# A change to a kernel

A Trainium2 kernel in raw Bass. Each change is traced through the code before it is run; then its result is given, and at the end why.

## The inputs

From the reference program:

~~~python
D_MODEL = 1024
BATCH = 1
SEQ = 1024
DEPTH = 2
MLA_HEADS = 4
MLA_Q_LORA = 256
MLA_KV_LORA = 128
MLA_NOPE = 64
MLA_ROPE = 32
MLA_V = 64
ROPE_THETA = 10000.0
LRU_WIDTH = 256
LRU_BLOCKS = 4
LRU_BLOCK_W = LRU_WIDTH // LRU_BLOCKS
CONV_WIDTH = 4
LRU_C = 8.0
SB_HEADS = 4
SB_HD = 64
HG_HEADS = 4
HG_DK = 64
HG_DV = 64
HG_CHUNK = 64
Q_BLOCK = 128
GROUP_W = MLA_HEADS * MLA_V
D_MIX = MLA_HEADS * MLA_V + LRU_WIDTH + SB_HEADS * SB_HD + HG_HEADS * HG_DV
FFN_HIDDEN = -(-8 * D_MODEL // (3 * 256)) * 256
NORM_EPS = 1e-6
MASK_VALUE = -1e30
LB_FLOOR = 1e-30
IN_WIDTHS = (MLA_Q_LORA, MLA_KV_LORA, MLA_ROPE,
             LRU_WIDTH, LRU_WIDTH,
             SB_HEADS * SB_HD, SB_HEADS * SB_HD, SB_HEADS * SB_HD,
             HG_HEADS * HG_DK, HG_HEADS * HG_DK, HG_HEADS * HG_DV, HG_HEADS * HG_DV)
D_IN = sum(IN_WIDTHS)
kernel_name = 'hybrid_parallel_mla_rglru_stickbreak_hgrn2'
~~~

The reference program's inputs, by name, type and shape:

~~~text
x: float32 [1, 1024, 1024]
positions: int32 [1, 1024]
ln1_g: float32 [2, 1024]
w_in: float32 [2, 1024, 2720]
mla_q_norm_g: float32 [2, 256]
mla_w_uq: float32 [2, 256, 384]
mla_kv_norm_g: float32 [2, 128]
mla_w_ukv: float32 [2, 128, 512]
lru_conv_w: float32 [2, 4, 256]
lru_conv_b: float32 [2, 256]
lru_w_a: float32 [2, 4, 64, 64]
lru_b_a: float32 [2, 256]
lru_w_x: float32 [2, 4, 64, 64]
lru_b_x: float32 [2, 256]
lru_lambda: float32 [2, 256]
hgrn_lb_logits: float32 [2, 256]
hgrn_norm_g: float32 [2, 256]
group_norm_g: float32 [2, 3, 256]
w_out: float32 [2, 1024, 1024]
ln2_g: float32 [2, 1024]
w_ffn_gate: float32 [2, 1024, 2816]
w_ffn_up: float32 [2, 1024, 2816]
w_ffn_down: float32 [2, 2816, 1024]
final_norm_g: float32 [1024]
~~~

## The kernel

This version passes the check below. Parts that the changes do not touch are left out, as marked.

~~~python
import math
import numpy as np
import concourse.bass as bass
from concourse import mybir
from contextlib import ExitStack
F32 = mybir.dt.float32
F32R = mybir.dt.float32r
I32 = mybir.dt.int32
U8 = mybir.dt.uint8
ACT = mybir.ActivationFunctionType
ALU = mybir.AluOpType
AX = mybir.AxisListType
P = 128
D = 1024
S = 1024
# ... lines 16 to 20 left out
Q_LORA, KV_LORA, NOPE, ROPE, HD = 256, 128, 64, 32, 64
# ... lines 22 to 24 left out
LRU_C = 8.0
# ... lines 26 to 28 left out
NCH = S // P
LEVELS = 7
D_IN = 2720
C_CQ, C_CKV, C_ROPE, C_X, C_GATE = 0, 256, 384, 416, 672
C_SBQ, C_SBK, C_SBV = 928, 1184, 1440
C_HQ, C_HF, C_HI, C_HG = 1696, 1952, 2208, 2464
MLA_SCALE = (NOPE + ROPE) ** -0.5
SB_SCALE = HD ** -0.5
LN_FLOOR = 2.0 ** -60
LN_SCALE = 1e15
# ... lines 39 to 52 stand in the diff
    with ctx:
        base = (nc.sbuf_base + 31) // 32 * 32
        cursor = [base]
        def fixed(name, shape, dtype=F32):
            size = math.prod(shape[1:]) * (1 if dtype == U8 else 4)
            t = nc.alloc_sbuf_tensor_at(name, shape, dtype, offset=cursor[0])
            cursor[0] += (size + 31) // 32 * 32
            return t
        CO = fixed("constants", [P, K_N])
# ... lines 62 to 68 stand in the diff
        WA = fixed("w_a_blocks", [P, P])
        WX = fixed("w_x_blocks", [P, P])
        RT = fixed("rope", [P, S])
        raw = [fixed(f"w_raw{i}", [P, 1024]) for i in range(2)]
        whi = [fixed(f"w_hi{i}", [P, 1024], F32R) for i in range(2)]
        wlo = [fixed(f"w_lo{i}", [P, 1024], F32R) for i in range(2)]
        NM = fixed("mla_neg_max", [P, 2, 2])
        RSUM = fixed("mla_row_sum", [P, 4, 2])
        GMS = fixed("group_mean_sq", [P, 2, TT])
        RS = fixed("rs", [P, S])
# ... lines 79 to 85 left out
        def at_r(name, kb, shape, dtype=F32):
            return nc.alloc_sbuf_tensor_at(name, shape, dtype, offset=R0 + kb * KB)
# ... lines 88 to 90 left out
        YC = at_r("y_c", 24, [P, TT, GROUP_W])
        h = at_r("h", 32, [P, KT, S])
        ps = ctx.enter_context(nc.psum_tensor("ps", [P, 8, HALF], F32))
        def pair(p, rows=slice(0, P)):
            return ps[rows, 2 * p:2 * p + 2, :]
        def wide(ap):
            return ap.rearrange("p (b n) -> p b n", b=2)
# ... lines 98 to 100 left out
        def sem(name):
            s = ctx.enter_context(nc.semaphore(name))
            names.append(s)
            return s
# ... lines 105 to 108 left out
        raw_loaded = sems("raw_loaded", 2)
        hi_split = sem("hi_split")
        slot_split = sem("slot_split")
        proj_done = sem("proj_done")
        bank_free = sems("pair_free", 4)
        small_loaded = sem("small_loaded")
# ... lines 115 to 120 left out
        dve_step = sem("dve_step")
# ... lines 122 to 124 left out
        def load_slot(sp, n, parts):
            if n >= 4:
                sp.wait_ge(slot_split, n - 3)
            for dst, src in parts:
                sp.dma_start(dst, src).then_inc(raw_loaded[n % 2], 16)
        def split_slot(pool, n, dmas, jobs, width=1024):
            i = n % 2
            pool.wait_ge(raw_loaded[i], 16 * dmas)
            if jobs:
                pool.wait_ge(proj_done, jobs)
            nc.gpsimd.tensor_tensor(whi[i][:, 0:width], raw[i][:, 0:width], ones[:, 0:1].broadcast_to([P, width]),
                                    ALU.mult).then_inc(hi_split, 1)
            pool.wait_ge(hi_split, n - 1)
            nc.gpsimd.tensor_tensor(wlo[i][:, 0:width], raw[i][:, 0:width],
                                    whi[i][:, 0:width].bitcast(F32),
                                    ALU.subtract).then_inc(slot_split, 1)
# ... lines 141 to 158 left out
        def project_slot(pe, n, job, p, before_k=None, order=None):
            if n >= 2:
                pe.wait_ge(slot_split, n - 1)
            last = product(pe, 2 * p, slot_lhs(n), u_rhs, KT, before_k, order)
            if job is not None:
                last.then_inc(proj_done, 1)
        def norm_sems(name):
            return tuple(sem(f"{name}_{part}") for part in ("sq", "acc", "hi", "lo"))
        def norm_act(act, F, m, SQ, hi, gain):
# ... lines 168 to 170 left out
            nc.scalar.activation(SQ[m % 2][:, :], h[:, m, :], ACT.Square).then_inc(sq, 1)
            nc.scalar.activation(hi, h[:, m, :], ACT.Copy, scale=gain).then_inc(hi_done, 1)
        def norm_pool(pool, F, m, SQ, ACC):
# ... lines 174 to 179 left out
            nc.gpsimd.tensor_tensor(ACC[:, :], SQ[0][:, :] if m == 1 else ACC[:, :], SQ[m % 2][:, :],
                                    ALU.add).then_inc(acc, 1)
# ... lines 182 to 192 left out
        def norm_rs(act, p, read):
            nc.scalar.activation(wide(RS[:, :]), pair(p), ACT.Ln, scale=1.0 / D,
                                 bias=eps[:, 0:1]).then_inc(read[0], 1)
            act.wait_ge(*read)
            nc.scalar.activation(RS[:, :], RS[:, :], ACT.Exp, scale=-0.5).then_inc(rstd_ready, 1)
        def ln1(m):
            return vecs[:, V_LN1 + m:V_LN1 + m + 1]
        def load_bd_slots(sp, row0):
            for n, c in enumerate((C_HF, C_HQ)):
                src = w_in[row0:row0 + D, c:c + P].rearrange("(k p) c -> p k c", p=P)
                sp.dma_start(raw[n][:, :].rearrange("p (k c) -> p k c", c=P), src).then_inc(raw_loaded[n], 16)
        XIN = [at_u(f"x_in{i}", 32 + 4 * i, [P, D]) for i in range(TT)]
        XSQ = [at_u(f"x_sq{i}", 4 * i, [P, D]) for i in range(2)]
        RD = at_r("rs_diagonal", 64, [P, TT, P])
# ... lines 207 to 212 stand in the diff
        RK = at_r("turns", 88, [64, S])
        x_loaded = sems("x_loaded", TT)
# ... lines 215 to 219 left out
        pos_done = sem("pos_done")
        norm0 = norm_sems("norm0")
# ... lines 222 to 233 stand in the diff
                    sp.dma_start(XIN[t][:, :], x[t * P:(t + 1) * P, :]).then_inc(x_loaded[t], 16)
                    if t == 1:
# ... lines 236 to 241 left out
            def _(pool):
# ... lines 243 to 245 left out
                for n in range(2):
                    split_slot(pool, n + 2, 1, 0)
            @block.vector
            def _(dve):
# ... lines 250 to 256 stand in the diff
                def step(ins):
                    nonlocal n
                    n += 1
                    ins.then_inc(lb_step, 1)
                    dve.wait_ge(lb_step, n)
                w = lambda i, a=0, b=2: LW[:, i, a:b]
                step(nc.vector.tensor_tensor(w(1), w(0), w(0, 2, 4), ALU.max))
                step(nc.vector.tensor_tensor(w(2), w(0), w(1), ALU.subtract))
                step(nc.vector.tensor_tensor(w(2, 2, 4), w(0, 2, 4), w(1), ALU.subtract))
# ... lines 266 to 287 left out
                def turn(ins):
                    nonlocal r
                    r += 1
                    ins.then_inc(rope_step, 1)
                    dve.wait_ge(rope_step, r)
                dve.wait_ge(pos_done, 1)
                turn(nc.vector.tensor_scalar(wide(AN[:, :]), pair(2, slice(0, 64)), CO[0:64, K_FREQ:K_FREQ + 1],
                                             None, ALU.mult))
                turn(nc.vector.tensor_scalar(RK[:, :], AN[:, :], 1.0 / (2 * math.pi), ROUND, ALU.mult, ALU.add))
                turn(nc.vector.tensor_scalar(RK[:, :], RK[:, :], ROUND, None, ALU.subtract))
# ... lines 298 to 303 stand in the diff
                    ident.rearrange("p (o c) -> p o c", o=1).broadcast_to([P, TT, P]), ALU.mult).then_inc(rs_diag, 1)
# ... lines 305 to 307 left out
                turn(nc.vector.tensor_scalar(RT[32:64, :], RT[32:64, :], CO[32:64, K_SIGN:K_SIGN + 1], None,
# ... lines 309 to 314 stand in the diff
                act.wait_ge(lb_step, 15)
                nc.scalar.activation(LW[:, 7:10, :], LW[:, 7:10, :], ACT.Ln).then_inc(ready0, 1)
                for t in range(TT):
# ... lines 318 to 320 left out
                    nc.scalar.activation(XSQ[t % 2][:, :], XIN[t][:, :], ACT.Square,
                                         accum_out=XMS[:, t:t + 1]).then_inc(x_sq, 1)
                    act.wait_ge(proj_done, t + 1)
                    nc.scalar.activation(
                        h[:, :, t * P:(t + 1) * P],
                        pair(t % 2).rearrange("p b (k t) -> p (b k) t", t=P), ACT.Copy).then_inc(h_written, 1)
                act.wait_ge(x_sq, TT)
                nc.scalar.activation(XMS[:, :], XMS[:, :], ACT.Ln, scale=1.0 / D, bias=eps[:, 0:1]).then_inc(x_rs, 1)
                act.wait_ge(x_rs, 1)
                nc.scalar.activation(XMS[:, :], XMS[:, :], ACT.Exp, scale=-0.5).then_inc(x_rs, 1)
                act.wait_ge(h_written, TT)
                for m in range(KT):
                    nc.scalar.activation(uhi[:, m, :], h[:, m, :], ACT.Copy, scale=ln1(m)).then_inc(norm0[2], 1)
                act.wait_ge(ms_done, 1)
                nc.scalar.activation(wide(RS[:, :]), pair(3), ACT.Copy).then_inc(rs_part, 1)
                act.wait_ge(rope_step, 7)
                nc.scalar.activation(RK[0:32, :], AN[0:32, :], ACT.Abs).then_inc(act_step, 1)
                act.wait_ge(act_step, 1)
                nc.scalar.activation(RT[0:32, :], RK[0:32, :], ACT.Sin, scale=-1.0,
                                     bias=half_pi[0:32, 0:1]).then_inc(ready0, 1)
# ... lines 341 to 347 stand in the diff
                    last = nc.tensor.matmul(ps[0:64, 4 + half, :], ones[0:1, 0:64],
                                            PF[0:1, half * HALF:(half + 1) * HALF], start=True, stop=True)
                last.then_inc(pos_done, 1)
                for t in range(TT):
# ... lines 352 to 358 left out
                    last.then_inc(proj_done, 1)
# ... lines 360 to 369 left out
                pe.wait_ge(slot_split, 1)
                product(pe, 0, slot_lhs(0), u_rhs, KT, before)
        end_of_block()
        bF, bT, bB, bM, bK, bCUM, bQ, bG, bV = (
# ... lines 374 to 378 left out
        EC = at_r("exp_cum", 68, [P, S])
        ST = at_r("states", 72, [P, NCH, P])
        XP = at_r("x_padded", 76, [P, S + 4])
        XC = at_r("x_conv", 81, [P, S])
        GT = at_r("gate", 85, [P, S])
        TR = at_r("rec_gate", 89, [P, S])
        TI = at_r("in_gate", 93, [P, S])
        GE = at_r("gelu", 97, [P, S])
        TH = at_r("tanh_log_a", 56, [P, S])
# ... lines 388 to 394 stand in the diff
        key_ready = sem("key_ready")
        f_soft2 = sem("f_soft2")
        logf_ready = sem("logf_ready")
        cum_ready = sem("cum_ready")
# ... lines 399 to 406 left out
        ec_ready = sem("ec_ready")
# ... lines 408 to 420 left out
        o_ready = sem("o_ready")
# ... lines 422 to 433 stand in the diff
        gelu_sq = sem("gelu_sq")
        gelu_in = sem("gelu_in")
# ... lines 436 to 438 left out
        def group_bd(l, pr):
            slots = [C_HF, C_HQ, C_HG, C_HI, C_X, C_GATE]
            def chunks(t, n=P):
                return t[:, :].rearrange("p (c t) -> p c t", t=n)
            def col(i):
                return pv[:, i:i + 1]
            with nc.Block() as block:
                @block.sync
                def _(sp):
# ... lines 448 to 452 left out
                    for n, (of_pair, of_latent) in ((6, (C_HF + P, C_CQ)), (7, (C_HQ + P, C_CQ + P))):
                        src = w_in[bass.ds(l * D, D), bass.ds(pr * (of_latent - of_pair) + of_pair, P)]
                        load_slot(sp, n, [(raw[n % 2][:, :].rearrange("p (k c) -> p k c", c=P),
                                           src.rearrange("(k p) c -> p k c", p=P))])
                    for W, src in ((WA, w_a), (WX, w_x)):
                        for j in range(2):
                            at = slice(64 * j, 64 * j + 64)
                            sp.dma_start(W[at, at], src[bass.ds((l * 4 + pr * 2 + j) * 64, 64), :])\
                                .then_inc(gate_loaded, 16)
                @block.gpsimd
                def _(pool):
# ... lines 464 to 476 stand in the diff
                        if chunk == 0:
# ... lines 478 to 502 left out
                    pe.wait_ge(bank_free[1], 2)
# ... lines 504 to 510 stand in the diff
                                                   bV[:, c * P:(c + 1) * P], ident)
                    last.then_inc(vT_done, 1)
                    pe.wait_ge(gate_loaded, 64)
                    pe.wait_ge(conv_step, 4)
# ... lines 515 to 538 left out
                    pe.wait_ge(gates_read, 2)
# ... lines 540 to 562 left out
                            last.then_inc(oms_done, 1)
                    pe.wait_ge(od_ready, 1)
# ... lines 565 to 581 stand in the diff
                    nc.scalar.activation(bT[:, :], bT[:, :], ACT.Exp, scale=-1.0).then_inc(f_soft2, 1)
                    act.wait_ge(f_soft2, 2)
# ... lines 584 to 622 stand in the diff
                    nc.scalar.activation(wide(bF[:, :]), pair(1), ACT.Ln, scale=1.0 / HD, bias=eps[:, 0:1])\
                        .then_inc(orstd, 1)
# ... lines 625 to 657 stand in the diff
                    nc.vector.scalar_tensor_tensor(bB[:, :], bF[:, :], 0.0, bT[:, :], ALU.min, ALU.subtract)\
# ... lines 659 to 667 stand in the diff
                    for c in range(NCH):
                        at = slice(c * P, (c + 1) * P)
                        nc.vector.tensor_tensor_scan(bCUM[:, at], ones[:, :], bM[:, at], 0.0, ALU.mult, ALU.add)\
                            .then_inc(cum_ready, 1)
                    dve.wait_ge(cum_ready, NCH)
                    def level_in(L):
                        n = 64 >> L
                        cum = bCUM[:, :].rearrange("p (b s n) -> p b s n", s=2, n=n)
# ... lines 676 to 681 left out
                        nc.vector.tensor_tensor(e[:, :, 0, :], mid, cum[:, :, 0, :], ALU.subtract).then_inc(e_in, 1)
                        nc.vector.tensor_tensor(e[:, :, 1, :], cum[:, :, 1, :], mid, ALU.subtract).then_inc(e_in, 1)
# ... lines 684 to 709 left out
                    def conv():
                        dve.wait_ge(proj_done, 4)
# ... lines 712 to 715 left out
                        nc.vector.tensor_scalar(XC[:, :], XP[:, 0:S], col(V_TAP), col(V_CB), ALU.mult, ALU.add)\
                            .then_inc(conv_step, 1)
                        for k in range(1, CONV):
                            dve.wait_ge(conv_step, k)
                            nc.vector.scalar_tensor_tensor(XC[:, :], XP[:, k:k + S], col(V_TAP + k), XC[:, :],
                                                           ALU.mult, ALU.add).then_inc(conv_step, 1)
                    level_in(0)
                    level_in(1)
# ... lines 724 to 742 stand in the diff
                    nc.vector.tensor_tensor(bQ[:, :], bQ[:, :], bK[:, :], ALU.mult).then_inc(qk_ready, 1)
                    dve.wait_ge(kdec_ready, 1)
                    dve.wait_ge(level_done, LEVELS)
                    nc.vector.tensor_tensor(bB[:, :], bK[:, :], bF[:, :], ALU.mult).then_inc(ke_ready, 1)
                    level_scores(LEVELS - 1)
# ... lines 748 to 761 stand in the diff
                    for c in range(NCH):
                        if c >= 1:
                            dve.wait_ge(st_ready, 2 * c)
                        for j in range(2):
                            r = slice(64 * j, 64 * j + 64)
                            upd = ps[r, 4 + c // 4, (c % 4) * P + 64 * j:(c % 4) * P + 64 * j + 64]
                            if c == 0:
                                ins = nc.vector.tensor_copy(ST[r, 0, r], upd)
                            else:
                                ins = nc.vector.scalar_tensor_tensor(ST[r, c, r], ST[r, c - 1, r],
                                                                     EC[r, (c + 1) * P - 1:(c + 1) * P], upd,
                                                                     ALU.mult, ALU.add)
                            ins.then_inc(st_ready, 1)
                    dve.wait_ge(diag_done, 1)
                    nc.vector.tensor_tensor(wide(bV[:, :]), pair(0), wide(bV[:, :]), ALU.mult).then_inc(od_ready, 1)
                    dve.wait_ge(od_ready, 1)
                    dve.wait_ge(o_done, 1)
# ... lines 779 to 803 stand in the diff
        SBK = at_r("sb_k", 40, [P, PAIRS, S])
# ... lines 805 to 814 left out
        RTMP = at_r("rope_tmp", 24, [P, S])
# ... lines 816 to 835 left out
        def latents(l):
# ... lines 837 to 852 left out
            with nc.Block() as block:
# ... lines 854 to 888 left out
                def _(pe):
                    for j, name in enumerate(LAT_JOBS):
# ... lines 891 to 897 left out
                        elif name in ("sum_q", "sum_kv"):
# ... lines 899 to 905 left out
                            last.then_inc(proj_done, 1)
                        elif name[:2] == "vT":
# ... lines 908 to 913 left out
                            last.then_inc(proj_done, 1)
                        else:
                            kind, pr = name[:2], int(name[-1])
                            n = SLOT[f"mla{pr}"]
                            pe.wait_ge(slot_split, n - 1)
# ... lines 919 to 925 left out
                            last.then_inc(proj_done, 1)
                @block.scalar
                def _(act):
                    def read(name, to):
                        j = JOB[name]
                        act.wait_ge(proj_done, j)
                        return nc.scalar.activation(to, pair(j % 4), ACT.Copy)
                    def done(name, ins):
                        ins.then_inc(bank_free[JOB[name] % 4], 1)
                    exp_and_ln()
                    def square(name, k, t):
                        act.wait_ge(bank_free[JOB[name] % 4], JOB[name] // 4 + 1)
                        nc.scalar.activation(LSQ[k][:, :], t, ACT.Square).then_inc(lat_sq, 1)
                    def latent_rs(name, width):
                        p, n = JOB[name] % 4, JOB[name] // 4 + 1
                        act.wait_ge(proj_done, JOB[name])
# ... lines 942 to 944 left out
                        nc.scalar.activation(LRS[:, :], LRS[:, :], ACT.Exp, scale=-0.5).then_inc(lat_rs, 1)
# ... lines 946 to 949 left out
                    for k in range(2):
                        act.wait_ge(lat_t, k + 1)
                        nc.scalar.activation(CQH[:, k, :], CQ[:, k, :], ACT.Copy).then_inc(lat_hi, 1)
                    latent_rs("sum_kv", KV_LORA)
                    act.wait_ge(lat_t, 3)
                    nc.scalar.activation(CKH[:, :], CKV[:, :], ACT.Copy).then_inc(lat_hi, 1)
                    done("vT_s0", read("vT_s0", SBV[:, 0, :, :].rearrange("p (b c) t -> p b (c t)", b=2)))
                    for pr in range(PAIRS):
                        for name, to in ((f"qn{pr}", QH), (f"kn{pr}", KH)):
                            j = JOB[name]
                            act.wait_ge(proj_done, j)
# ... lines 961 to 975 left out
                def _(dve):
                    def read(name, to):
# ... lines 978 to 1016 left out
                    for pr in range(PAIRS):
                        j = JOB[f"qp{pr}"]
                        dve.wait_ge(proj_done, j)
                        for i in range(2):
# ... lines 1021 to 1026 left out
                            ins = nc.vector.tensor_tensor(wide(RTMP[64:96, :]),
# ... lines 1028 to 1086 left out
        def group_ac(pr):
            with nc.Block() as block:
# ... lines 1089 to 1146 left out
                def _(dve):
# ... lines 1148 to 1154 left out
                    for s in range(JOBS + 4):
                        if s >= 3:
                            dve.wait_ge(pv_done, s - 2)
                            if s - 3 < JOBS:
# ... lines 1159 to 1161 left out
                                ins = nc.vector.tensor_scalar(
                                    YA[:, tile_of(i), bass.ds(pr * P + (i % 2) * HD, HD)], ps[:, 3, 0:HD],
                                    RSUM[:, i % 4, 1:2], None, ALU.mult)
                            if s >= 4:
# ... lines 1166 to 1168 left out
                                ins = nc.vector.tensor_copy(YC[:, tile_of(i), bass.ds(pr * P + (i % 2) * HD, HD)],
# ... lines 1170 to 1325 left out
        def output_ffn(l):
# ... lines 1327 to 1403 left out
            with nc.Block() as block:
# ... lines 1405 to 1526 left out
                def _(act):
# ... lines 1528 to 1548 left out
                    nc.scalar.activation(BRS[:, :], BRS[:, :], ACT.Exp, scale=-0.5).then_inc(b_rstd, 1)
                    for j, _, g, half, tile in AC_TILES:
                        gain = vecs[:, V_GN + 4 * g + half:V_GN + 4 * g + half + 1]
                        act.wait_ge(proj_done, j + 1)
                        nc.scalar.activation(wide(uhi[:, tile, :]), pair(j % 4), ACT.Copy, scale=gain)\
                            .then_inc(mix_hi, 1)
                    for t in range(PAIRS):
                        act.wait_ge(b_t, t + 1)
                        nc.scalar.activation(uhi[:, 2 + t, :], BT[t][:, :], ACT.Copy).then_inc(mix_hi, 1)
# ... lines 1558 to 1561 left out
                    act.wait_ge(proj_done, J_NORM + 1)
# ... lines 1563 to 1576 left out
                def _(dve):
                    nc.vector.tensor_tensor(GSQ[:, TT:, :], YC[:, :, :], YC[:, :, :], ALU.mult).then_inc(c_sq, 1)
                    dve.wait_ge(c_sq, 1)
                    nc.vector.tensor_reduce(GMS[:, 1, :], GSQ[:, TT:, :], AX.X, ALU.add).then_inc(c_sq, 1)
# ... lines 1581 to 1590 left out
                    for n, (j, _, g, half, tile) in enumerate(AC_TILES):
                        gain = vecs[:, V_GN + 4 * g + half:V_GN + 4 * g + half + 1]
                        dve.wait_ge(mix_hi, PAIRS + n + 1)
                        nc.vector.scalar_tensor_tensor(wide(ulo[:, tile, :]), pair(j % 4), gain,
                                                       wide(uhi[:, tile, :].bitcast(F32)),
                                                       ALU.mult, ALU.subtract).then_inc(bank_free[j % 4], 1)
                    for t in range(PAIRS):
                        dve.wait_ge(mix_hi, PAIRS + 4 + t + 1)
                        nc.vector.tensor_tensor(ulo[:, 2 + t, :], BT[t][:, :], uhi[:, 2 + t, :].bitcast(F32),
                                                ALU.subtract).then_inc(mix_lo, 1)
                    dve.wait_ge(h_loaded, 16 * KT)
                    for m in range(KT):
                        j = J_OUT + m
                        dve.wait_ge(proj_done, j + 1)
# ... lines 1605 to 1625 left out
        def final():
            with nc.Block() as block:
# ... lines 1628 to 1636 left out
                def _(pe):
                    for k in range(KT):
# ... lines 1639 to 1644 left out
                        last.then_inc(proj_done, 1)
                @block.scalar
                def _(act):
                    for k in range(KT):
                        act.wait_ge(proj_done, k + 1)
# ... lines 1650 to 1653 left out
                def _(dve):
                    for k in range(KT):
                        if k >= 3:
                            dve.wait_ge(proj_done, k - 2)
# ... lines 1658 to 1683 left out
    for L in range(LEVELS):
# ... lines 1685 to 1693 left out
        for pr in range(PAIRS):
# ... lines 1695 to 1699 left out
def kernel(x, positions, ln1_g, w_in, mla_q_norm_g, mla_w_uq, mla_kv_norm_g, mla_w_ukv,
           lru_conv_w, lru_conv_b, lru_w_a, lru_b_a, lru_w_x, lru_b_x, lru_lambda,
           hgrn_lb_logits, hgrn_norm_g, group_norm_g, w_out, ln2_g,
# ... lines 1703 to 1705 left out
    arrays = dict(
        x=x.reshape(S, D), positions=positions.reshape(1, S),
        vec_table=vector_table(ln1_g, ln2_g, mla_q_norm_g, mla_kv_norm_g, group_norm_g, lru_conv_w, lru_conv_b,
                               lru_b_a, lru_b_x, lru_lambda, hgrn_norm_g, final_norm_g),
# ... lines 1710 to 1716 stand in the diff
    nc = bacc.Bacc("TRN2", target_bir_lowering=False, num_devices=1)
    ap = {name: nc.dram_tensor(name, a.shape, mybir.dt.from_np(a.dtype), kind="ExternalInput").ap()
          for name, a in arrays.items()}
    out = nc.dram_tensor("out", (S, D), F32, kind="ExternalOutput").ap()
    build(nc, out=out, **ap)
    r = run_bass_kernel_spmd(nc, [arrays], core_ids=[0])
    return r.results[0]["out"].reshape(1, S, D)
~~~

## The check

Each version is built for the chip and then run in the instruction-level simulator with its race detector on. The run must end, and the outputs must be finite and agree with the reference within bounds. A version can fail by a data race, a semaphore race, a deadlock, NaN or inf, wrong values, a read of memory that it has not written, or a refusal by the build. The simulator fills memory that was never written with NaN and refuses most reads of bytes that still belong to an earlier tile.

## Change 1, to the kernel above

~~~diff
--- before.py
+++ after.py
@@ -39,14 +39,14 @@
 PAIR_ROWS = 9
 V_TAP, V_CB, V_BA, V_BX, V_LAM, V_HG = 0, 4, 5, 6, 7, 8
 V_LN1, V_LN2, V_QN, V_KVN, V_GN, V_ROWS = 18, 26, 34, 36, 37, 43
-W_LBA, W_LBC, W_LBD, W_C1, W_T0, W_T1, W_T2, W_T3, W_T4, W_N = 9, 10, 11, 12, 13, 14, 15, 16, 17, 18
+W_LBA, W_LBC, W_LBD, W_C1, W_N = 9, 10, 11, 12, 13
 K_ID, K_NEGS, K_NEGC, K_HEADS, K_FREQ, K_SIGN, K_N = 0, 128, 256, 384, 512, 513, 514
 TWO_PI_1 = 6.28125
 TWO_PI_2 = float(np.float32(np.round((2 * math.pi - 6.28125) * 2 ** 20) / 2 ** 20))
 TWO_PI_3 = float(np.float32(2 * math.pi - 6.28125 - TWO_PI_2))
 ROUND = 1.5 * 2.0 ** 23
 PI_BELOW = 3.1415925
-def build(nc, x, positions, vec_table, w_in, w_uq, w_ukv, w_a, w_x, lb_logits, w_out,
+def build(nc, x, positions, vec_table, w_in, w_uq, w_ukv, w_a, w_x, lb_logits, lam, w_out,
           w_gate, w_up, w_down, consts, level_masks, out):
     h_dram = nc.dram_tensor("h_spill", (D, S), F32).ap()
     ctx = ExitStack()
@@ -62,7 +62,7 @@
         LM = fixed("level_mask", [P, LEVELS * 64], U8)
         ones = fixed("ones", [P, P])
         vecs = fixed("vectors", [P, V_ROWS])
-        lbt = fixed("lower_bound", [P, 3, 4])
+        lbt = fixed("lower_bound", [P, 4, 4])
         pv = fixed("pair_vectors", [P, W_N])
         eps = fixed("eps", [P, 1])
         half_pi = fixed("half_pi", [P, 1])
@@ -207,6 +207,7 @@
         XMS = at_r("x_mean_sq", 72, [P, TT])
         LMI = at_r("level_mask_int", 92, [P, LEVELS * 64], I32)
         LW = at_r("lb_work", 73, [P, 12, 4])
+        LV = at_r("lam_work", 74, [P, 6, 4])
         PI_ = at_r("pos_int", 76, [1, S], I32)
         PF = at_r("pos_float", 80, [1, S])
         AN = at_r("angle", 84, [64, S])
@@ -222,12 +223,15 @@
         ready0 = sem("ready0")
         rope_step = sem("rope_step")
         lb_step = sem("lb_step")
+        lam_soft = sem("lam_soft")
+        lam_step = sem("lam_step")
         with nc.Block() as block:
             @block.sync
             def _(sp):
                 sp.dma_start(CO[:, :], consts[:, :]).then_inc(small_loaded, 16)
                 sp.dma_start(LMI[:, :], level_masks[:, :]).then_inc(small_loaded, 16)
                 sp.dma_start(LW[:, 0, :], lb_logits[:, :]).then_inc(small_loaded, 16)
+                sp.dma_start(LV[:, 0, :], lam[:, :]).then_inc(small_loaded, 16)
                 sp.dma_start(PI_[:, :], positions[:, :]).then_inc(small_loaded, 16)
                 sp.dma_start(vecs[:, :], vec_table[0:P, :]).then_inc(small_loaded, 16)
                 for t in range(TT):
@@ -250,7 +254,7 @@
                 nc.vector.memset(ones[:, :], 1.0).then_inc(ready0, 1)
                 nc.vector.memset(eps[:, :], EPS).then_inc(ready0, 1)
                 nc.vector.memset(half_pi[:, :], math.pi / 2).then_inc(ready0, 1)
-                dve.wait_ge(small_loaded, 80)
+                dve.wait_ge(small_loaded, 96)
                 nc.vector.tensor_copy(LM[:, :], LMI[:, :]).then_inc(dve_step, 1)
                 nc.vector.tensor_copy(PF[:, :], PI_[:, :]).then_inc(pos_ready, 1)
                 n = 0
@@ -298,6 +302,26 @@
                 for part in (TWO_PI_1, TWO_PI_2, TWO_PI_3):
                     turn(nc.vector.scalar_tensor_tensor(AN[:, :], RK[:, :], -part, AN[:, :], ALU.mult, ALU.add))
                 turn(nc.vector.tensor_scalar(AN[:, :], AN[:, :], PI_BELOW, -PI_BELOW, ALU.min, ALU.max))
+                c = 0
+                def lam_next(ins):
+                    nonlocal c
+                    c += 1
+                    ins.then_inc(lam_step, 1)
+                    dve.wait_ge(lam_step, c)
+                v = lambda i: LV[:, i, :]
+                dve.wait_ge(lam_soft, 2)
+                lam_next(nc.vector.tensor_scalar(v(5), v(0), -1.0, 0.0, ALU.mult, ALU.max))
+                lam_next(nc.vector.tensor_scalar(v(2), v(1), 2.0, None, ALU.add))
+                lam_next(nc.vector.reciprocal(v(2), v(2)))
+                lam_next(nc.vector.tensor_tensor(v(2), v(2), v(1), ALU.mult))
+                lam_next(nc.vector.tensor_tensor(v(3), v(2), v(2), ALU.mult))
+                lam_next(nc.vector.tensor_scalar(v(4), v(3), 1.0 / 17, 1.0 / 15, ALU.mult, ALU.add))
+                for term in (13, 11, 9, 7, 5, 3, 1):
+                    lam_next(nc.vector.tensor_tensor(v(4), v(4), v(3), ALU.mult))
+                    lam_next(nc.vector.tensor_scalar(v(4), v(4), 1.0 / term, None, ALU.add))
+                lam_next(nc.vector.tensor_tensor(v(4), v(4), v(2), ALU.mult))
+                lam_next(nc.vector.scalar_tensor_tensor(v(4), v(4), 2.0, v(5), ALU.mult, ALU.add))
+                lam_next(nc.vector.tensor_scalar(lbt[:, 3, :], v(4), -LRU_C, None, ALU.mult))
                 dve.wait_ge(x_rs, 2)
                 nc.vector.tensor_tensor(
                     RD[:, :, :], XMS[:, :].rearrange("p (t o) -> p t o", o=1).broadcast_to([P, TT, P]),
@@ -309,6 +333,10 @@
                                              ALU.mult))
             @block.scalar
             def _(act):
+                act.wait_ge(small_loaded, 96)
+                nc.scalar.activation(LV[:, 1, :], LV[:, 0, :], ACT.Abs).then_inc(lam_soft, 1)
+                act.wait_ge(lam_soft, 1)
+                nc.scalar.activation(LV[:, 1, :], LV[:, 1, :], ACT.Exp, scale=-1.0).then_inc(lam_soft, 1)
                 act.wait_ge(lb_step, 3)
                 nc.scalar.activation(LW[:, 3, :], LW[:, 2, :], ACT.Exp).then_inc(ready0, 1)
                 act.wait_ge(ready0, 5)
@@ -341,7 +369,7 @@
                 nc.scalar.activation(RT[32:64, :], AN[32:64, :], ACT.Sin).then_inc(ready0, 1)
             @block.tensor
             def _(pe):
-                pe.wait_ge(small_loaded, 80)
+                pe.wait_ge(small_loaded, 96)
                 pe.wait_ge(ready0, 3)
                 pe.wait_ge(pos_ready, 1)
                 for half in range(2):
@@ -388,7 +416,6 @@
         LE = [bF, bT]
         KL = [bB, bM]
         pair_vecs = sem("pair_vecs")
-        lam_part = sem("lam_part")
         f_soft = sem("f_soft")
         b_ready = sem("b_ready")
         kx_ready = sem("kx_ready")
@@ -422,12 +449,10 @@
         osq_ready = sem("osq_ready")
         oms_done = sem("oms_done")
         orstd = sem("orstd")
-        gelu_part = sem("gelu_part")
-        pool_scaled = sem("pool_scaled")
         conv_step = sem("conv_step")
         gates_done = sem("gates_done")
         gates_read = sem("gates_read")
-        la_ready = sem("la_ready")
+        decay_sq = sem("decay_sq")
         decay_ready = sem("decay_ready")
         neg_ready = sem("neg_ready")
         root_ready = sem("root_ready")
@@ -464,13 +489,6 @@
                     nc.gpsimd.memset(SC[:, :, :, :], 0.0).then_inc(sc_zero, 1)
                     nc.gpsimd.memset(ST[:, :, :], 0.0).then_inc(st_zero, 1)
                     nc.gpsimd.memset(XP[:, 0:3], 0.0).then_inc(st_zero, 1)
-                    for n in range(2, len(slots) + 2):
-                        split_slot(pool, n, n // 2, n - 2)
-                        if n in (4, 5, 7):
-                            t, (read, count) = {4: (bG, (bank_free[0], 2)), 5: (bV, (bank_free[1], 2)),
-                                                7: (GT, (bank_free[1], 3))}[n]
-                            pool.wait_ge(read, count)
-                            nc.gpsimd.tensor_tensor(t[:, :], t[:, :], RS[:, :], ALU.mult).then_inc(pool_scaled, 1)
                 @block.tensor
                 def _(pe):
                     def level(L, chunk):
@@ -504,7 +522,7 @@
                     project_slot(pe, 5, 5, 1, two_levels(3))
                     for c in range(NCH):
                         level(5, c)
-                    pe.wait_ge(pool_scaled, 2)
+                    pe.wait_ge(bank_free[1], 2)
                     pe.wait_ge(sc_ready, 10)
                     for c in range(NCH):
                         last = nc.tensor.transpose(ps[:, 4 + c // 4, (c % 4) * P:(c % 4 + 1) * P],
@@ -565,17 +583,25 @@
                     project_slot(pe, len(slots), None, 0, head_sums)
                 @block.scalar
                 def _(act):
+                    def slot_hi(n):
+                        i = n % 2
+                        act.wait_ge(raw_loaded[i], 16 * (n // 2))
+                        if n > 2:
+                            act.wait_ge(proj_done, n - 2)
+                        nc.scalar.activation(whi[i][:, :], raw[i][:, :], ACT.Copy).then_inc(hi_split, 1)
                     exp_and_ln()
+                    nc.scalar.activation(pv[:, 0:PAIR_ROWS], vecs[:, bass.ds(pr * PAIR_ROWS, PAIR_ROWS)], ACT.Copy)\
+                        .then_inc(pair_vecs, 1)
+                    nc.scalar.activation(pv[:, W_LBA:W_LBA + 4].rearrange("p (i o) -> p i o", o=1),
+                                         lbt[:, :, bass.ds(l * 2 + pr, 1)], ACT.Copy).then_inc(pair_vecs, 1)
                     act.wait_ge(pair_vecs, 2)
-                    nc.scalar.activation(col(W_T0), col(V_LAM), ACT.Abs).then_inc(lam_part, 1)
-                    act.wait_ge(lam_part, 1)
-                    nc.scalar.activation(col(W_T0), col(W_T0), ACT.Exp, scale=-1.0).then_inc(lam_part, 1)
                     act.wait_ge(bank_free[0], 1)
                     nc.scalar.activation(bT[:, :], bF[:, :], ACT.Abs).then_inc(f_soft, 1)
                     act.wait_ge(f_soft, 1)
                     nc.scalar.activation(bT[:, :], bT[:, :], ACT.Exp, scale=-1.0).then_inc(f_soft, 1)
                     act.wait_ge(f_soft, 2)
                     nc.scalar.activation(bT[:, :], bT[:, :], ACT.Ln, bias=1.0).then_inc(f_soft, 1)
+                    slot_hi(2)
                     act.wait_ge(b_ready, 1)
                     nc.scalar.activation(bT[:, :], bB[:, :], ACT.Abs, bias=col(W_LBD)).then_inc(f_soft2, 1)
                     act.wait_ge(f_soft2, 1)
@@ -584,39 +610,40 @@
                     nc.scalar.activation(bT[:, :], bT[:, :], ACT.Ln, bias=1.0).then_inc(f_soft2, 1)
                     act.wait_ge(kx_ready, 1)
                     nc.scalar.activation(bK[:, :], bF[:, :], ACT.Exp, bias=col(W_LBC)).then_inc(key_ready, 1)
-                    act.wait_ge(cum_ready, NCH)
-                    nc.scalar.activation(EC[:, :], bCUM[:, :], ACT.Exp).then_inc(ec_ready, 1)
+                    slot_hi(3)
                     for L in range(LEVELS):
                         act.wait_ge(e_in, 2 * (L + 1))
                         nc.scalar.activation(LE[L % 2][:, :], LE[L % 2][:, :], ACT.Exp).then_inc(e_ready, 1)
-                        if L == 1:
-                            act.wait_ge(proj_done, 2)
-                            nc.scalar.activation(wide(bG[:, :]), pair(0), ACT.Copy).then_inc(bank_free[0], 1)
-                        if L == 3:
-                            act.wait_ge(proj_done, 3)
-                            nc.scalar.activation(wide(bV[:, :]), pair(1), ACT.Copy).then_inc(bank_free[1], 1)
+                        if L == 0:
+                            act.wait_ge(cum_ready, NCH)
+                            nc.scalar.activation(EC[:, :], bCUM[:, :], ACT.Exp).then_inc(ec_ready, 1)
+                        if L in (2, 4, 5):
+                            slot_hi({2: 4, 4: 5, 5: 6}[L])
                     act.wait_ge(vT_done, 1)
                     nc.scalar.activation(VTOK[:, :, :].rearrange("p (b c) t -> p b (c t)", b=2), pair(2),
                                          ACT.Copy).then_inc(vtok_ready, 1)
-                    act.wait_ge(proj_done, 5)
-                    nc.scalar.activation(wide(GT[:, :]), pair(1), ACT.Copy).then_inc(bank_free[1], 1)
                     act.wait_ge(kx2_ready, 1)
                     nc.scalar.activation(bF[:, :], bF[:, :], ACT.Exp).then_inc(kdec_ready, 1)
                     act.wait_ge(gates_done, 1)
                     nc.scalar.activation(wide(TR[:, :]), pair(0), ACT.Sigmoid, bias=col(V_BA)).then_inc(gates_read, 1)
                     nc.scalar.activation(wide(TI[:, :]), pair(1), ACT.Sigmoid, bias=col(V_BX)).then_inc(gates_read, 1)
-                    act.wait_ge(pool_scaled, 3)
+                    act.wait_ge(bank_free[1], 3)
                     nc.scalar.activation(GE[:, :], GT[:, :], ACT.Square).then_inc(gelu_sq, 1)
+                    act.wait_ge(bank_free[0], 3)
+                    act.wait_ge(conv_step, 4)
                     nc.scalar.activation(XP[:, 0:S], bG[:, :], ACT.Sigmoid).then_inc(silu_th, 1)
                     act.wait_ge(gelu_in, 1)
-                    nc.scalar.activation(GE[:, :], GE[:, :], ACT.Sigmoid, scale=2 * math.sqrt(2 / math.pi))\
+                    nc.scalar.activation(GE[:, :], GE[:, :], ACT.Sigmoid, scale=2 * math.sqrt(2 / math.pi) * 0.044715)\
                         .then_inc(gelu_th, 1)
-                    act.wait_ge(la_ready, 1)
+                    act.wait_ge(gates_read, 2)
                     act.wait_ge(level_done, LEVELS)
-                    nc.scalar.activation(TH[:, :], TR[:, :], ACT.Tanh).then_inc(decay_ready, 1)
+                    nc.scalar.activation(TH[:, :], TR[:, :], ACT.Tanh, scale=col(W_C1)).then_inc(decay_ready, 1)
                     exp_and_ln()
                     act.wait_ge(dve_step, 1)
-                    nc.scalar.activation(XP[:, 0:S], TR[:, :], ACT.Exp).then_inc(decay_ready, 1)
+                    nc.scalar.activation(XP[:, 0:S], TR[:, :], ACT.Exp, scale=col(W_C1)).then_inc(decay_ready, 1)
+                    act.wait_ge(decay_ready, 2)
+                    nc.scalar.activation(XC[:, :], XP[:, 0:S], ACT.Square).then_inc(decay_sq, 1)
+                    slot_hi(7)
                     act.wait_ge(o_ready, 1)
                     nc.scalar.activation(bQ[:, :], bCUM[:, :], ACT.Square).then_inc(osq_ready, 1)
                     act.wait_ge(oms_done, 1)
@@ -625,33 +652,16 @@
                     act.wait_ge(orstd, 1)
                     nc.scalar.activation(bF[:, :], bF[:, :], ACT.Exp, scale=-0.5).then_inc(orstd, 1)
                     act.wait_ge(neg_ready, 1)
+                    nc.scalar.activation(TH[:, :], TH[:, :], ACT.Relu, scale=-1.0).then_inc(root_ready, 1)
+                    act.wait_ge(root_ready, 1)
                     nc.scalar.activation(TH[:, :], TH[:, :], ACT.Sqrt).then_inc(root_ready, 1)
                 @block.vector
                 def _(dve):
-                    nc.vector.tensor_copy(pv[:, 0:PAIR_ROWS], vecs[:, bass.ds(pr * PAIR_ROWS, PAIR_ROWS)])\
-                        .then_inc(pair_vecs, 1)
-                    nc.vector.tensor_copy(pv[:, W_LBA:W_LBA + 3].rearrange("p (i o) -> p i o", o=1),
-                                          lbt[:, :, bass.ds(l * 2 + pr, 1)]).then_inc(pair_vecs, 1)
-                    dve.wait_ge(pair_vecs, 2)
-                    n = 2
-                    def step(ins):
-                        nonlocal n
-                        n += 1
-                        ins.then_inc(pair_vecs, 1)
-                        dve.wait_ge(pair_vecs, n)
-                    nc_ts = nc.vector.tensor_scalar
-                    step(nc_ts(col(W_T1), col(V_LAM), -1.0, 0.0, ALU.mult, ALU.max))
-                    dve.wait_ge(lam_part, 2)
-                    step(nc_ts(col(W_T2), col(W_T0), 2.0, None, ALU.add))
-                    step(nc.vector.reciprocal(col(W_T2), col(W_T2)))
-                    step(nc.vector.tensor_tensor(col(W_T2), col(W_T2), col(W_T0), ALU.mult))
-                    step(nc.vector.tensor_tensor(col(W_T3), col(W_T2), col(W_T2), ALU.mult))
-                    step(nc_ts(col(W_T4), col(W_T3), 1.0 / 17, 1.0 / 15, ALU.mult, ALU.add))
-                    for term in (13, 11, 9, 7, 5, 3, 1):
-                        step(nc_ts(col(W_T4), col(W_T4), col(W_T3), 1.0 / term, ALU.mult, ALU.add))
-                    step(nc.vector.tensor_tensor(col(W_T4), col(W_T4), col(W_T2), ALU.mult))
-                    step(nc.vector.scalar_tensor_tensor(col(W_T4), col(W_T4), 2.0, col(W_T1), ALU.mult, ALU.add))
-                    step(nc_ts(col(W_C1), col(W_T4), -LRU_C, None, ALU.mult))
+                    def slot_lo(n):
+                        i = n % 2
+                        dve.wait_ge(hi_split, n - 1)
+                        nc.vector.tensor_tensor(wlo[i][:, :], raw[i][:, :], whi[i][:, :].bitcast(F32),
+                                                ALU.subtract).then_inc(slot_split, 1)
                     nc.vector.tensor_tensor(wide(bF[:, :]), pair(0), wide(RS[:, :]), ALU.mult).then_inc(bank_free[0], 1)
                     dve.wait_ge(bank_free[0], 1)
                     dve.wait_ge(f_soft, 3)
@@ -659,9 +669,11 @@
                         .then_inc(b_ready, 1)
                     dve.wait_ge(b_ready, 1)
                     nc.vector.tensor_tensor(bF[:, :], bB[:, :], bF[:, :], ALU.subtract).then_inc(kx_ready, 1)
+                    dve.wait_ge(pair_vecs, 2)
                     nc.vector.tensor_scalar(bM[:, :], bB[:, :], col(W_LBC), col(W_LBA), ALU.add, ALU.max)\
                         .then_inc(logf_ready, 1)
                     dve.wait_ge(logf_ready, 1)
+                    slot_lo(2)
                     dve.wait_ge(f_soft2, 3)
                     nc.vector.tensor_tensor(bM[:, :], bM[:, :], bT[:, :], ALU.add).then_inc(logf_ready, 1)
                     dve.wait_ge(logf_ready, 2)
@@ -724,19 +736,36 @@
                     dve.wait_ge(proj_done, 1)
                     nc.vector.tensor_tensor(wide(bQ[:, :]), pair(1), wide(RS[:, :]), ALU.mult)\
                         .then_inc(bank_free[1], 1)
+                    slot_lo(3)
                     for L in range(LEVELS):
                         level_keys(L)
                         if L >= 1:
                             level_scores(L - 1)
                         if L + 2 < LEVELS:
                             level_in(L + 2)
+                        if L == 1:
+                            dve.wait_ge(proj_done, 2)
+                            nc.vector.tensor_tensor(wide(bG[:, :]), pair(0), wide(RS[:, :]), ALU.mult)\
+                                .then_inc(bank_free[0], 1)
+                        if L == 2:
+                            slot_lo(4)
+                        if L == 3:
+                            dve.wait_ge(proj_done, 3)
+                            nc.vector.tensor_tensor(wide(bV[:, :]), pair(1), wide(RS[:, :]), ALU.mult)\
+                                .then_inc(bank_free[1], 1)
                         if L == 4:
+                            slot_lo(5)
                             conv()
+                        if L == 5:
+                            slot_lo(6)
                     cum = chunks(bCUM)
                     dve.wait_ge(e_ready, LEVELS)
                     dve.wait_ge(ql_ready, 2 * LEVELS)
                     nc.vector.tensor_tensor(chunks(bF), cum[:, :, P - 1:P].broadcast_to([P, NCH, P]), cum,
                                             ALU.subtract).then_inc(kx2_ready, 1)
+                    dve.wait_ge(proj_done, 5)
+                    nc.vector.tensor_tensor(wide(GT[:, :]), pair(1), wide(RS[:, :]), ALU.mult)\
+                        .then_inc(bank_free[1], 1)
                     dve.wait_ge(ec_ready, 1)
                     nc.vector.tensor_tensor(bT[:, :], bQ[:, :], EC[:, :], ALU.mult).then_inc(qe_ready, 1)
                     dve.wait_ge(qe_ready, 1)
@@ -748,14 +777,11 @@
                     dve.wait_ge(keT_done, 1)
                     nc.vector.tensor_copy(wide(bM[:, :]), pair(3)).then_inc(ket_ready, 1)
                     dve.wait_ge(gelu_sq, 1)
-                    nc.vector.tensor_scalar(GE[:, :], GE[:, :], 0.044715, 1.0, ALU.mult, ALU.add)\
-                        .then_inc(gelu_part, 1)
-                    dve.wait_ge(gelu_part, 1)
-                    nc.vector.tensor_tensor(GE[:, :], GE[:, :], GT[:, :], ALU.mult).then_inc(gelu_in, 1)
+                    nc.vector.scalar_tensor_tensor(GE[:, :], GE[:, :], 1.0 / 0.044715, GT[:, :], ALU.add, ALU.mult)\
+                        .then_inc(gelu_in, 1)
                     dve.wait_ge(silu_th, 1)
                     nc.vector.tensor_tensor(bG[:, :], XP[:, 0:S], bG[:, :], ALU.mult).then_inc(dve_step, 1)
                     dve.wait_ge(gates_read, 2)
-                    nc.vector.tensor_scalar(TR[:, :], TR[:, :], col(W_C1), None, ALU.mult).then_inc(la_ready, 1)
                     nc.vector.tensor_tensor(TI[:, :], TI[:, :], XC[:, :], ALU.mult).then_inc(dve_step, 1)
                     dve.wait_ge(upd_done, 1)
                     dve.wait_ge(st_zero, 1)
@@ -779,25 +805,22 @@
                     nc.vector.tensor_tensor(wide(bCUM[:, :]), pair(3), wide(bV[:, :]), ALU.add).then_inc(o_ready, 1)
                     dve.wait_ge(gelu_th, 1)
                     nc.vector.tensor_tensor(GE[:, :], GE[:, :], GT[:, :], ALU.mult).then_inc(dve_step, 1)
-                    dve.wait_ge(decay_ready, 2)
-                    nc.vector.tensor_tensor(bK[:, :], XP[:, 0:S], XP[:, 0:S], ALU.mult).then_inc(dve_step, 1)
-                    dve.wait_ge(dve_step, 4)
-                    nc.vector.scalar_tensor_tensor(bK[:, :], bK[:, :], 1.0, TH[:, :], ALU.add, ALU.mult)\
-                        .then_inc(dve_step, 1)
-                    dve.wait_ge(dve_step, 5)
-                    nc.vector.tensor_scalar(TH[:, :], bK[:, :], -1.0, 0.0, ALU.mult, ALU.max).then_inc(neg_ready, 1)
+                    dve.wait_ge(decay_sq, 1)
+                    nc.vector.scalar_tensor_tensor(TH[:, :], XC[:, :], 1.0, TH[:, :], ALU.add, ALU.mult)\
+                        .then_inc(neg_ready, 1)
                     dve.wait_ge(orstd, 2)
                     nc.vector.scalar_tensor_tensor(bCUM[:, :], bCUM[:, :], col(V_HG), bF[:, :], ALU.mult, ALU.mult)\
                         .then_inc(dve_step, 1)
-                    dve.wait_ge(dve_step, 6)
+                    dve.wait_ge(dve_step, 4)
                     nc.vector.tensor_tensor(YD[:, bass.ds(pr, 1), :].rearrange("p o s -> p (o s)"),
                                             bCUM[:, :], bG[:, :], ALU.mult).then_inc(dve_step, 1)
-                    dve.wait_ge(root_ready, 1)
+                    slot_lo(7)
+                    dve.wait_ge(root_ready, 2)
                     nc.vector.tensor_tensor(TI[:, :], TI[:, :], TH[:, :], ALU.mult).then_inc(dve_step, 1)
-                    dve.wait_ge(dve_step, 8)
+                    dve.wait_ge(dve_step, 6)
                     nc.vector.tensor_tensor_scan(bB[:, :], XP[:, 0:S], TI[:, :], 0.0, ALU.mult, ALU.add)\
                         .then_inc(dve_step, 1)
-                    dve.wait_ge(dve_step, 9)
+                    dve.wait_ge(dve_step, 7)
                     nc.vector.tensor_tensor(YB[:, bass.ds(pr, 1), :].rearrange("p o s -> p (o s)"),
                                             bB[:, :], GE[:, :], ALU.mult).then_inc(dve_step, 1)
         SBQ = at_r("sb_q", 32, [P, PAIRS, S])
@@ -1710,7 +1733,7 @@
         w_in=w_in.reshape(-1, D_IN), w_uq=mla_w_uq.reshape(-1, mla_w_uq.shape[-1]),
         w_ukv=mla_w_ukv.reshape(-1, mla_w_ukv.shape[-1]),
         w_a=lru_w_a.reshape(-1, 64), w_x=lru_w_x.reshape(-1, 64),
-        lb_logits=hgrn_lb_logits.reshape(-1, P).T, w_out=w_out.reshape(-1, D),
+        lb_logits=hgrn_lb_logits.reshape(-1, P).T, lam=lru_lambda.reshape(-1, P).T, w_out=w_out.reshape(-1, D),
         w_gate=w_ffn_gate.reshape(-1, FFN), w_up=w_ffn_up.reshape(-1, FFN), w_down=w_ffn_down.reshape(-1, D))
     arrays["consts"], arrays["level_masks"] = constants()
     arrays = {name: np.ascontiguousarray(a) for name, a in arrays.items()}
~~~

### Trace

1. The hunks in order.
- Constants: `W_N` falls 18 to 13, and `W_C1` stays 12. `build` gains `lam`.
- `lbt` grows to `[P, 4, 4]`.
- `LV` is placed at 74 KB. `lam_soft` and `lam_step` are new.
- A sixth small DMA raises the `small_loaded` waits to 96.
- The softplus of lambda moves to block 0, on DVE and ACT.
- Several semaphores are removed, and `decay_sq` is added.
- Pool loses its loop of slot splits and RS scalings.
- PE waits on `bank_free[1]` instead of `pool_scaled`.
- ACT gains `slot_hi` and the `pv` copies, and loses the evacuations of bG, bV and GT.
- DVE gains `slot_lo` and those evacuations.
- Gelu, decay and root are rearranged. The host adds `lam`.

2. Space and operands. `lbt` goes from 48 to 64 bytes, and the 32-byte rounding gives 64 both times. `pv` goes from 72 (rounded to 96) to 52 (rounded to 64). `LW` at 73 KB takes 192 bytes, `LV` at 74 KB takes 96, and `PI_` starts at 76 KB. Nothing overlaps there.

3. Is the lambda column written before use? Six DMAs give 96. ACT writes `LV[:,1]` twice, with `lam_soft` 1 then 2, and DVE waits for 2. Every later link goes through `lam_next`, which waits for its own count. The last one writes `lbt[:, 3, :]`. The copy into `pv[:, W_LBA:W_LBA + 4]` fills columns 9 to 12, so `W_C1` has a writer, and index `l * 2 + pr` matches the host's transpose. This closes.

4. Slot counts. `slot_hi(2)` waits for `raw_loaded[0]` at 16. `slot_hi(3)` waits for 16 and `proj_done` 1. `slot_hi(4)` waits for 32 and `proj_done` 2. `slot_lo(n)` waits for `hi_split` n-1 and raises `slot_split` to n-1. Thus slots 2, 3, 4, 5 give `slot_split` 1, 2, 3, 4. `project_slot` asks for `slot_split` n-1 before any of its product, and `load_slot` asks for n-3 from n = 4. The numbers agree with the removed Pool loop, so buffer reuse is sound. What remains is whether each engine reaches its half.

5. First trips. DVE issues `slot_lo(2)` after the first `logf_ready`. ACT has issued `slot_hi(2)` before waiting for `b_ready`, so that pair proceeds. `slot_lo(3)` follows the bQ evacuation (`proj_done` 1), and ACT reaches `slot_hi(3)` after `kx_ready`. In the loop at L = 0, DVE forms keys 0 and `level_in(2)`. At L = 1 it runs `level_scores(0)` and `level_in(3)`, then evacuates bG at `proj_done` 2, giving `bank_free[0]` = 2. The early trips need no split that stands later on DVE, unless an unprinted PE line ties level 0 to a later slot.

6. Can a DVE wait in the loop depend on a split that DVE issues afterwards? On PE, slot 5 is `project_slot(pe, 5, 5, 1, two_levels(3))`, followed by `level(5, c)` for all chunks. By its name and by the level 5 loop that follows, `two_levels(3)` carries levels 3 and 4, fed between the k steps as `before_k`. `project_slot` first runs `pe.wait_ge(slot_split, n - 1)`, which is 4 here. No instruction of level 3 leaves PE before that.

7. DVE at L = 4 executes `level_keys(4)`, then `level_scores(3)`, then `level_in(6)`, and only then `slot_lo(5)`. By then `slot_split` is at most 3, from slots 2, 3 and 4. `level_scores(3)` has to take level 3's result from PSUM, so it must follow PE's level 3. Its body is left out, but `pe.wait_ge(sc_ready, 10)` before the transposes overwrite pair 2, and the `level_done` count, show that PE levels and DVE score reads are counted against each other. The cycle is: DVE in `level_scores(3)` needs PE level 3; PE level 3 needs `slot_split` 4; `slot_split` 4 needs `slot_lo(5)` behind that read on DVE. The Trainium skill states that VectorE's queue is strict FIFO, so the later `slot_lo(5)` cannot overtake.

8. Did another engine formerly break this cycle? Yes: the removed block ran on Pool, where `split_slot(pool, 5, 2, 3)` needed only the raw load, `proj_done` 3 and the RS scaling of bG ahead of it, and no score. Nothing else increments `slot_split` in this block now. ACT's `slot_hi(5)` at L = 4 supplies only `hi_split`. The same pattern at L = 2 places `slot_lo(4)` behind `level_scores(1)`. The PE lines of slot 4 are left out, so that earlier stop is only likely.

9. Remaining places: XC in the decay part. ACT runs `activation(XC[:, :], XP[:, 0:S], ACT.Square)` after `dve_step` 1 and `decay_ready` 2. DVE reads XC in `TI * XC`, which is the second `dve_step` increment; the first is `bG`. `decay_ready` comes from ACT alone. The waits printed on ACT reach only 1, so no line orders the read before the overwrite. Does the previous `gates_read` 2 help? It is ACT's own increment and releases the DVE read, so it orders nothing afterwards. This is a write-after-read race in its own right, later in the block than step 7.

10. XP for the silu. ACT waits for `conv_step` 4 and `bank_free[0]` 3, so conv has read XP before the Sigmoid overwrites it; bG was written earlier on DVE, and that count covers it. Gelu: `(g² + 1/0.044715)·g`, scaled by 0.044715, equals the former expression. Root: `-(a²+1)·tanh` through Relu with scale -1 gives the former max with 0. The `dve_step` sequence is bG 1, TI 2, GE 3, bCUM 4, YD 5, TI 6, scan 7, so the waits 4, 6 and 7 fit.

11. Weighing. The XC overwrite is an unordered pair on printed lines, but it lies after the level loop. The slot cycle comes earlier and holds on every schedule, provided `level_scores(3)` waits for PE's level 3, as a read of its result must. The forecast is that the run stops in the level loop, with DVE waiting for scores and PE for `slot_split`; the XC race is the alternative if the unprinted level lines break the cycle.

Verdict before the run: it deadlocks (chance of passing: 5 in 100).

### Result

The version deadlocked.

~~~text
DeadlockException: Deadlock detected!
simulate(): machine quiescent with 6 timeline(s) still parked — deadlock:
  Core 0: PL waits for SP, SP waits for PL.
  The program has branches, so an instruction said to be still to come may never run.
  Core 0: PL is stuck at I-1548 (EventSemaphore, just after kernel.py:491): barrier_Pool_Activation_PE_DVE_SP_gather (Sem96) is 0 and must be >= 4. SP I-1545 (Drain, just after kernel.py:485) would add 1, but comes 11 instructions after I-6749, where SP is stuck; 35 more instructions would add to it.
  Core 0: SP is stuck at I-6749 (FusedRegOps, just before kernel.py:129): slot_split (Sem103) is 2 and must be >= 3. PL I-1761 (TensorTensor, kernel.py:138) would add 1, but comes 10 instructions after I-1548, where PL is stuck; 37 more instructions would add to it.
  Core 0: ACT is stuck at I-1288 (Activation, kernel.py:616): e_in (Sem151) is 8 and must be >= 10. DVE I-1360 (TensorTensor, kernel.py:694) adds 1 on each pass of its loop, and DVE is stuck in that loop at I-1393; 13 more instructions would add to it.
  Core 0: PE is stuck at I-904 (EventSemaphore, just before kernel.py:501): slot_split (Sem103) is 2 and must be >= 3. PL I-1761 (TensorTensor, kernel.py:138) would add 1, but comes 10 instructions after I-1548, where PL is stuck; 37 more instructions would add to it.
  Core 0: DVE is stuck at I-1393 (EventSemaphore, just before kernel.py:720): level_done (Sem154) is 1 and must be >= 2. PE I-895 (Matmult, kernel.py:501) adds 1 on each pass of its loop, and PE is stuck in that loop at I-904; 6 more instructions would add to it.
~~~

## Trying a fix

Step 8 found it for slot 4: DVE waits for `level_done` 2 in `level_scores(1)`, PE for `slot_split` 3, which `slot_lo(4)` raises afterwards. Step 7 gives the slot 5 twin. Each split must precede those scores, after the preceding evacuation. Step 9's XC race needs `dve_step` 2.

~~~diff
--- before.py
+++ after.py
@@ -640,5 +640,5 @@
                     nc.scalar.activation(TH[:, :], TR[:, :], ACT.Tanh, scale=col(W_C1)).then_inc(decay_ready, 1)
                     exp_and_ln()
-                    act.wait_ge(dve_step, 1)
+                    act.wait_ge(dve_step, 2)
                     nc.scalar.activation(XP[:, 0:S], TR[:, :], ACT.Exp, scale=col(W_C1)).then_inc(decay_ready, 1)
                     act.wait_ge(decay_ready, 2)
@@ -748,5 +748,4 @@
                             nc.vector.tensor_tensor(wide(bG[:, :]), pair(0), wide(RS[:, :]), ALU.mult)\
                                 .then_inc(bank_free[0], 1)
-                        if L == 2:
                             slot_lo(4)
                         if L == 3:
@@ -754,6 +753,6 @@
                             nc.vector.tensor_tensor(wide(bV[:, :]), pair(1), wide(RS[:, :]), ALU.mult)\
                                 .then_inc(bank_free[1], 1)
+                            slot_lo(5)
                         if L == 4:
-                            slot_lo(5)
                             conv()
                         if L == 5:
~~~

`slot_lo(4)` at L = 1 needs `slot_hi(4)`, whose `e_in` 6 comes from L = 0. `slot_lo(5)` at L = 3 needs `e_in` 10 from L = 2 and `proj_done` 3. Neither waits for a later score. `dve_step` 2 needs only `gates_read` 2, which ACT has already raised. The remaining risk is a race or a wait in left-out lines, or a second fault later in the block; the counts themselves are unchanged, so passing is likely. Chance of passing: 82 in 100.

The patched version passed the check.

The run confirms that the split order and the `dve_step` wait together pass; neither hunk was tested alone, and the patched version was not run on a chip. Both splits stay on DVE. The wait also holds the XP Exp, which needed 1; before the XC Square would do. The message puts the wait for `level_done` 2 just before line 720, whose text is left out; that it stands in `level_scores(1)` is inferred. "needs only `gates_read` 2" is false: `silu_th` and `keT_done` waits stand ahead too.

## Why change 1 failed

The rule is that an in-order engine cannot give an increment from behind a wait that depends on it; the skill page gives VectorE as strict FIFO. Before the change Pool did both halves of the split, outside DVE's order, so no score read stood ahead of slot 4's split in its engine's queue. The Pool and SP pair in the headline is a consequence: Pool has finished its share and waits at the barrier.

A chip would hang too, since the code's waits decide the case.

The trace in hindsight. Steps 6 to 8 decided it: a split queued on DVE behind the score read that needs it. Step 7 is false for this run in "DVE at L = 4 executes": DVE stops in trip L = 2. Step 11 repeats that place through `level_scores(3)`. Step 8 held the slot 4 instance "only likely"; the message settles it. These steps rested on left-out level bodies and a reading of `two_levels(3)`. The slot 5 cycle was never reached; the patched version moves that split too. The XC overwrite of step 9 is unordered in the printed lines but was not reached either; the patched version raises the `dve_step` wait to 2.

To carry over. When work moves onto an engine that also consumes the results it feeds, place it in that engine's order and check that no wait ahead of it needs, directly or through other engines, the increment it gives.
